# A change to a kernel

A Trainium2 kernel in Tile. Each change is traced through the code before it is run; then its result is given, and at the end why.

## The inputs

From the reference program:

~~~python
D_MODEL = 2048
BATCH = 1
SEQ = 512
DEPTH = 2
SB_HEADS = 8
SB_HEAD_DIM = 128
SB_WIDTH = SB_HEADS * SB_HEAD_DIM
POOL_WINDOWS = (2, 4, 8, 16)
POOL_GROUPS = len(POOL_WINDOWS)
POOL_WIDTH = D_MODEL - SB_WIDTH
POOL_GROUP_DIM = POOL_WIDTH // POOL_GROUPS
MIX_WIDTH = SB_WIDTH + POOL_WIDTH
EVEN_IN = 4 * SB_WIDTH + 2 * POOL_WIDTH
BLOCK_Q = 128
RWKV_HEAD_DIM = 64
RWKV_HEADS = D_MODEL // RWKV_HEAD_DIM
DECAY_LORA = 96
ICLR_LORA = 96
GN_EPS = 64e-5
L2_EPS = 1e-12
LN_EPS = 1e-5
DEEPNORM_ALPHA = (2 * DEPTH) ** 0.25
DEEPNORM_BETA = (8 * DEPTH) ** -0.25
N_EVEN = (DEPTH + 1) // 2
N_ODD = DEPTH // 2
kernel_name = "hybrid_stickbreak_pool_rwkv7"
_drawn_inputs = setup_inputs
def setup_inputs(seed: int = 0) -> dict:
    key = jax.random.key(seed)
    ks = list(jax.random.split(key, 32))
    f32 = jnp.float32
    def nrm(i, shape, scale):
        return scale * jax.random.normal(ks[i], shape, f32)
    def unif(i, shape, lo, hi):
        return jax.random.uniform(ks[i], shape, f32, lo, hi)
    D = D_MODEL
    H, N = RWKV_HEADS, RWKV_HEAD_DIM
    return {
        'x': nrm(0, (BATCH, SEQ, D), 1.0),
        'ev_w_in': nrm(1, (N_EVEN, D, EVEN_IN), D ** -0.5),
        'ev_w_pool': nrm(2, (N_EVEN, POOL_GROUPS, POOL_GROUP_DIM, POOL_GROUP_DIM), POOL_GROUP_DIM ** -0.5),
        'ev_pool_scale': 1.0 + nrm(3, (N_EVEN, POOL_WIDTH), 0.1),
        'ev_w_out': nrm(4, (N_EVEN, MIX_WIDTH, D), DEEPNORM_BETA * MIX_WIDTH ** -0.5),
        'od_mu': unif(5, (N_ODD, 6, D), 0.0, 1.0),
        'od_w_r': nrm(6, (N_ODD, D, D), D ** -0.5),
        'od_w_k': nrm(7, (N_ODD, D, D), D ** -0.5),
        'od_w_v': nrm(8, (N_ODD, D, D), D ** -0.5),
        'od_w_g': nrm(9, (N_ODD, D, D), D ** -0.5),
        'od_w0': unif(10, (N_ODD, D), -6.0, 1.0),
        'od_w1': nrm(11, (N_ODD, D, DECAY_LORA), D ** -0.5),
        'od_w2': nrm(12, (N_ODD, DECAY_LORA, D), 0.5 * DECAY_LORA ** -0.5),
        'od_a0': nrm(13, (N_ODD, D), 0.1),
        'od_a1': nrm(14, (N_ODD, D, ICLR_LORA), D ** -0.5),
        'od_a2': nrm(15, (N_ODD, ICLR_LORA, D), 0.5 * ICLR_LORA ** -0.5),
        'od_k_k': 0.85 + nrm(16, (N_ODD, D), 0.05),
        'od_k_a': 1.0 + nrm(17, (N_ODD, D), 0.05),
        'od_r_k': nrm(18, (N_ODD, H, N), 0.1),
        'od_gn_w': 1.0 + nrm(19, (N_ODD, D), 0.05),
        'od_gn_b': nrm(20, (N_ODD, D), 0.02),
        'od_w_o': nrm(21, (N_ODD, D, D), DEEPNORM_BETA * D ** -0.5),
        'ln_g': 1.0 + nrm(22, (DEPTH, D), 0.02),
        'ln_b': nrm(23, (DEPTH, D), 0.02),
    }
def setup_inputs(seed=0):
    import zlib
    import numpy as np
    out = dict(_drawn_inputs(seed))
    spreads = {}
    factors = {'ev_pool_scale': 4.506,
     'od_w1': 8.0,
     'od_w2': 8.0,
     'od_a0': 8.0,
     'od_k_k': 38.881,
     'od_k_a': 6.398,
     'od_gn_w': 7.106,
     'od_gn_b': 26.939}
    for name, (base, spread) in spreads.items():
        noise = np.random.default_rng([zlib.crc32(name.encode()), seed]).standard_normal(out[name].shape)
        drawn = base * np.exp(spread * noise) if base else spread * noise
        out[name] = __import__('jax').numpy.asarray(drawn.astype(out[name].dtype))
    for name, factor in factors.items():
        out[name] = (out[name] * factor).astype(out[name].dtype)
    return out
~~~

## The kernel

This version passes the check below. Parts that the changes do not touch are left out, as marked.

~~~python
import math
from contextlib import ExitStack
import concourse.bass as bass
import concourse.tile as tile
from concourse import mybir
from concourse.masks import make_identity
F32 = mybir.dt.float32
F32R = mybir.dt.float32r
I32 = mybir.dt.int32
AF = mybir.ActivationFunctionType
ALU = mybir.AluOpType
AX = mybir.AxisListType
PSUM = bass.MemoryType.PSUM
DRAM = bass.MemoryType.DRAM
P = 128
S = 512
D = 2048
NK = D // P
NT = S // P
ALPHA = 4.0 ** 0.25
LN_EPS = 1e-5
GN_EPS = 64e-5
L2_EPS = 1e-12
BIG = 1.0e30
PO, LA, VP, LV, GP, VJ = (13.5, 20), (8, 15), (21.5, 25), (16, 24.5), (0.5, 9), (5.5, 17)
Q14, A13, B13, A14, B14, A15, B15, Q15 = (0, 3), (0.5, 5.5), (6, 12), (0, 10), (3, 12), (0, 9), (0.5, 11.5), (0, 11.5)
class Kernel:
    def __init__(self, ctx, tc, ins, out):
        self.ctx, self.tc, self.nc = ctx, tc, tc.nc
        self.i = ins
        self.side = []
        self.out = out
    def pump(self):
        if self.side:
            self.side.pop(0)()
    def flush(self):
        while self.side:
            self.pump()
    def setup(self):
        nc, tc, ctx = self.nc, self.tc, self.ctx
        self.cst = ctx.enter_context(tc.tile_pool(name="cst", bufs=1))
        self.dram = ctx.enter_context(tc.tile_pool(name="dram", bufs=1, space=DRAM))
# ... lines 43 to 45 left out
        c.tile([P, 40], F32, name="pad0")
        ident = self.ident = c.tile([P, P], F32, name="ident")
        make_identity(nc, ident)
        self.eps = {}
        for e in (LN_EPS, GN_EPS):
            t = self.eps[e] = c.tile([P, 1], F32, name=f"eps{len(self.eps)}")
            nc.gpsimd.memset(t, e)
    def open_pools(self):
        tc = self.tc
        self.ps_ctx = self.ctx.enter_context(ExitStack())
        self.psg = self.ps_ctx.enter_context(tc.tile_pool(name="psg", bufs=4, space=PSUM))
        self.psa = self.ps_ctx.enter_context(tc.tile_pool(name="psa", bufs=4, space=PSUM))
        self.wctx = self.ctx.enter_context(ExitStack())
        self.wp = self.wctx.enter_context(tc.tile_pool(name="wp", bufs=3))
        self.ww = 1024
    def run(self):
        nc, tc = self.nc, self.tc
        self.setup()
        cp = self.lctx.enter_context(tc.tile_pool(name="cst1", bufs=1, side="right"))
        mixed, mix_ctx = self.layer0(cp)
        xhat_d = self.dram.tile([S, D], F32, name="xhat_d")
        x1_ctx = self.ctx.enter_context(ExitStack())
        xp = x1_ctx.enter_context(tc.tile_pool(name="x1", bufs=1))
        x1 = [xp.tile([P, S + 1], F32, name=f"x1_{k}") for k in range(NK)]
        for k in range(NK):
            nc.gpsimd.memset(x1[k][:, 0:1], 0.0)
        self.layer0_out(mixed, xhat_d, x1)
        mix_ctx.close()
        x1_d = self.dram.tile([S, D], F32, name="x1_d")
        mixed, y_d = self.layer1(x1, x1_ctx, xhat_d, x1_d)
        self.psg = self.ctx.enter_context(tc.tile_pool(name="psg1", bufs=4, space=PSUM))
        self.layer1_out(x1_d, mixed, y_d)
    def vectors(self):
# ... lines 79 to 103 left out
        with self.tc.tile_pool(name="vecs", bufs=len(groups)) as vp:
            for gi, (g, used) in enumerate(groups):
                t = vp.tile([P, P], F32, tag="vrow", name=f"vrow{gi}")
                for n, f, at, r in g:
                    nc.sync.dma_start(t[at:at + r, :], f)
                pt = self.psa.tile([P, 512], F32, tag="a", name=f"vps{gi}")
                nc.tensor.transpose(pt[:, :used], t[:used, :], self.ident[:used, :used])
                v = self.cst.tile([P, used], F32, name=f"vec{gi}")
# ... lines 112 to 114 left out
    def split(self, hi, lo, src, eng=None, parts=1):
        self.nc.scalar.copy(hi, src)
        n = src.shape[1] // parts
        for q in range(parts):
            sl = slice(q * n, q * n + n)
            (eng or self.nc.vector).tensor_sub(lo[:, sl], src[:, sl], hi[:, sl].bitcast(F32))
    def mm3(self, ps, ah, al, bh, bl, start, stop):
        mm = self.nc.tensor.matmul
        mm(ps, ah, bh, start=start, stop=False)
        mm(ps, ah, bl, start=False, stop=False)
        mm(ps, al, bh, start=False, stop=stop)
    def wunit(self, ap, a, b, pool=None, bufs=None, eng=None):
        pool = pool or self.wp
        ww = self.ww
        raw = self.wp.tile([P, ww], F32, tag="wraw", name="wraw", bufs=3)[:, :a * b].rearrange("p (a b) -> p a b", a=a)
        self.nc.sync.dma_start(raw, ap)
        kw = {"bufs": bufs} if bufs else {}
        hi = pool.tile([P, ww], F32R, tag="whi", name="whi", **kw)[:, :a * b].rearrange("p (a b) -> p a b", a=a)
        lo = pool.tile([P, ww], F32R, tag="wlo", name="wlo", **kw)[:, :a * b].rearrange("p (a b) -> p a b", a=a)
        self.split(hi, lo, raw, eng, a if eng else 1)
        return hi, lo
    def gemm_a(self, W, c0, xs, evac, kblocks=NK, feed=None):
        ps = [self.psg.tile([P, S], F32, tag="g", name=f"ga{n}") for n in range(2)]
# ... lines 138 to 155 left out
    def rsqrt(self, pool, v, eps, n, name, rows=P):
        nc = self.nc
        T = lambda tag, dt=F32: pool.tile([rows, n], dt, tag=tag, name=tag + name)
# ... lines 159 to 173 left out
    def rsqrt_eps(self, pool, v, eps, n, name, scale=1.0):
        nc = self.nc
        T = lambda tag: pool.tile([P, n], F32, tag=tag, name=tag + name, bufs=2)
# ... lines 177 to 190 left out
    def layer0(self, cp):
        nc, tc, i = self.nc, self.tc, self.i
        x = i["x"][0]
        W = i["ev_w_in"][0]
        xs_ctx = ExitStack()
        xp = xs_ctx.enter_context(tc.tile_pool(name="x0", bufs=1))
        xs = [xp.tile([P, 2, S], F32R, name=f"x0_{k}") for k in range(NK)]
        with tc.tile_pool(name="xload", bufs=2) as lp:
            for c in range(4):
                xc = lp.tile([P, NT, 512], F32, tag="xc", name="xc")
                nc.sync.dma_start(xc, x[:, c * 512:(c + 1) * 512].rearrange("(t p) d -> p t d", p=P))
                for kk in range(4):
                    pt = self.psa.tile([P, S], F32, tag="a", name="xT")
# ... lines 204 to 208 left out
        with tc.tile_pool(name="c1tmp", bufs=1) as tp:
            self.consts1(cp, tp)
        mixp_ctx = ExitStack()
        op = xs_ctx.enter_context(tc.tile_pool(name="o0", bufs=1))
        oh = [op.tile([P, S], F32, name=f"oh{h}") for h in range(8)]
        pl = xs_ctx.enter_context(tc.tile_pool(name="pl", bufs=1))
# ... lines 215 to 219 left out
        mp = mixp_ctx.enter_context(tc.tile_pool(name="mix0", bufs=1, side="right"))
        mixed = [mp.tile([P, 2, S], F32R, name=f"mixed{k}") for k in range(NK)]
# ... lines 222 to 232 left out
    def attention(self, ctx, W, xs, oh):
        nc, tc = self.nc, self.tc
        cp = ctx.enter_context(tc.tile_pool(name="attc", bufs=1))
        ap = ctx.enter_context(tc.tile_pool(name="att", bufs=1))
        nc.scalar.preload_act_table_set("natural_log_exp_and_others")
        msk = cp.tile([P, P], F32, name="msk")
        nc.gpsimd.memset(msk, 1.0)
        nc.gpsimd.affine_select(msk, msk, [[1, P]], ALU.is_gt, 0.0, base=0, channel_multiplier=-1)
        tmp = cp.tile([P, P], F32, name="atmp")
        tri = cp.tile([P, P], F32R, name="tri")
        ones = cp.tile([P, P], F32R, name="ones")
        mbig = cp.tile([P, P], F32R, name="mbig")
        idr = cp.tile([P, P], F32R, name="idr")
        tmp2 = cp.tile([P, P], F32, name="atmp2")
# ... lines 247 to 258 left out
        TOT = 1280
        qscale = float(128 ** -0.5)
        for hp in range(4):
            q, k, vT = {}, {}, {}
            def ev_q(n, ps):
                t = q[n] = ap.tile([P, 2, S], F32R, tag="q", name="q", bufs=2)
                nc.scalar.activation(t[:, 0, :], ps, AF.Copy, scale=qscale)
                nc.vector.scalar_tensor_tensor(t[:, 1, :], ps, qscale, t[:, 0, :].bitcast(F32), ALU.mult, ALU.subtract)
            def ev_k(n, ps):
                t = k[n] = ap.tile([P, 2, S], F32R, tag="k", name="k", bufs=2)
                self.split(t[:, 0, :], t[:, 1, :], ps)
            def ev_v(n, ps):
                t = vT[n] = ap.tile([P, S], F32, tag="vT", name="vT", bufs=2)
                nc.scalar.copy(t, ps)
# ... lines 273 to 281 left out
    def head(self, ap, q, k, vT, o, msk, tri, ones, mbig, idr, off, width, bank, bcol, boff, bw, TOT):
        nc = self.nc
        mm = nc.tensor.matmul
        vt = self.psa.tile([P, S], F32, tag="a", name="vt")
        for s in range(4):
            nc.tensor.transpose(vt[:, s * P:(s + 1) * P], vT[:, s * P:(s + 1) * P], self.ident)
        v = ap.tile([P, 2, S], F32R, tag="v", name="v", bufs=2)
        self.split(v[:, 0, :], v[:, 1, :], vt)
        z = [self.psa.tile([P, S], F32, tag="a", name=f"z{b}") for b in range(3)]
        e = ap.tile([P, TOT], F32, tag="e", name="e")
        sp = ap.tile([P, TOT], F32, tag="sp", name="sp")
# ... lines 293 to 296 left out
        zc = ap.tile([P, TOT], F32, tag="zc", name="zc")
# ... lines 298 to 306 left out
        sh = ap.tile([P, 2, TOT], F32R, tag="sh", name="sh")
        self.split(sh[:, 0, :], sh[:, 1, :], sp)
        yield
        inc = [self.psa.tile([P, S], F32, tag="a", name=f"inc{b}") for b in range(3)]
# ... lines 311 to 321 left out
        w = ap.tile([P, TOT], F32, tag="e", name="w")
        nc.scalar.activation(w, zc, AF.Exp)
        wh = ap.tile([P, 2, TOT], F32R, tag="sh", name="wh")
        self.split(wh[:, 0, :], wh[:, 1, :], w)
        yield
        po = self.psa.tile([P, S], F32, tag="a", name="po")
# ... lines 328 to 333 left out
    def gate(self, ap, ps, val, mixed):
        nc = self.nc
        th = ap.tile([P, S], F32, tag="th", name="th", bufs=2)
        nc.scalar.activation(th, ps, AF.Tanh, scale=0.5)
        nc.vector.scalar_tensor_tensor(th, th, 1.0, ps, ALU.add, ALU.mult)
        nc.vector.tensor_mul(th, th, val)
        self.split(mixed[:, 0, :], mixed[:, 1, :], th)
    def pooling(self, ap, W, xs):
        nc, tc = self.nc, self.tc
        rc = ap.tile([P, 16], F32, name="rc")
        for t in range(16):
            nc.gpsimd.memset(rc[:, t:t + 1], 1.0 / (t + 1))
        hs = ap.tile([P, 8], F32, name="hs")
        nc.vector.tensor_scalar(hs, self.vec["psc"], 0.5, None, ALU.mult)
        PAD = 16
        for g in range(4):
            win = 2 << g
            pd = {}
            def ev_u(n, ps):
                a = ap.tile([P, PAD + S], F32, tag="pa", name="pa")
                b = ap.tile([P, PAD + S], F32, tag="pb", name="pb")
                cc = ap.tile([P, PAD + S], F32, tag="pc", name="pc")
# ... lines 356 to 366 left out
                t = pd[n] = ap.tile([P, 2, S], F32R, tag="pd", name="pd", bufs=2)
# ... lines 368 to 371 left out
            for n in range(2):
                pm = self.psa.tile([P, S], F32, tag="a", name="pm")
# ... lines 374 to 376 left out
                t = ap.tile([P, S], F32, tag="ob", name="ob", bufs=2)
                nc.scalar.activation(t, pm, AF.Copy, scale=hs[:, 2 * g + n:2 * g + n + 1])
                yield t
    def proj_ln(self, ctx, W, mixed, residual, after, first=None, start=None):
        nc, tc = self.nc, self.tc
        rp = ctx.enter_context(tc.tile_pool(name="wres", bufs=1))
        sp = ctx.enter_context(tc.tile_pool(name="lns", bufs=1))
        st = [sp.tile([P, D], F32, name=f"s{t}") for t in range(NT)]
        stats = [sp.tile([P, 8, 6], F32, name=f"st{t}") for t in range(NT)]
        def unit(c0, k0, nk, w, pool=None, bufs=None):
            return self.wunit(W[k0 * P:(k0 + nk) * P, c0:c0 + w].rearrange("(k p) n -> p k n", p=P),
                              nk, w, pool, bufs)
        def evac(t, c0, w, ps):
            sl = st[t][:, c0:c0 + w]
            nc.vector.scalar_tensor_tensor(sl, residual(t, c0, w), ALPHA, ps, ALU.mult, ALU.add)
            for j in range(c0, c0 + w, 256):
                nc.vector.bn_stats(stats[t][:, j // 256, :], st[t][:, j:j + 256])
        def mms(ps, t, k, w, kk):
            tk = slice(t * P, (t + 1) * P)
            self.mm3b(ps, mixed[k][:, 0, tk], mixed[k][:, 1, tk], w[0][:, kk, :], w[1][:, kk, :], k == 0, k == NK - 1)
        for c0, wd in ((0, 512), (512, 512), (1024, 512), (1536, 256)):
# ... lines 398 to 402 left out
            ps = [self.psg.tile([P, 512], F32, tag="g", name=f"gb{t}")[:, :wd] for t in range(NT)]
# ... lines 404 to 420 left out
        for t in range(NT):
            ps = self.psg.tile([P, 512], F32, tag="g", name="gb")[:, :256]
# ... lines 423 to 425 left out
            mv = sp.tile([P, 2], F32, tag="mv", name="mv", bufs=2)
# ... lines 427 to 434 left out
    def mm3b(self, ps, ah, al, bh, bl, start, stop):
        mm = self.nc.tensor.matmul
        mm(ps, ah, bh, start=start, stop=False)
        mm(ps, al, bh, start=False, stop=False)
        mm(ps, ah, bl, start=False, stop=stop)
    def layer0_out(self, mixed, xhat_d, x1):
        nc, tc = self.nc, self.tc
        x = self.i["x"][0]
        with ExitStack() as ctx:
            xr = ctx.enter_context(tc.tile_pool(name="xres", bufs=2))
            def residual(t, c0, w):
                r = xr.tile([P, 512], F32, tag="xr", name="xr")[:, :w]
                nc.sync.dma_start(r, x[t * P:(t + 1) * P, c0:c0 + w])
                return r
            def after(t, sf, mean, rstd):
# ... lines 450 to 452 left out
                for c in range(4):
                    pt = self.psa.tile([P, 512], F32, tag="a", name="x1ps")
# ... lines 455 to 466 left out
    def consts1(self, cp, tp):
        nc = self.nc
        f = lambda n, w=P: tp.tile([P, w], F32, name="c1" + n)
        mk = self.mk = cp.tile([P, 192], F32, name="mk")
# ... lines 471 to 481 left out
        self.md = cp.tile([P, 64], F32, name="md")
        nc.vector.tensor_copy(self.md, t16)
        nc.vector.tensor_sub(t32, t32, t16)
        self.om = cp.tile([P, 2], F32, name="om")
        nc.vector.tensor_copy(self.om, t32[:, ::32])
        self.hm = cp.tile([P, 2], F32, name="hm")
# ... lines 488 to 493 left out
        self.qm = cp.tile([P, 2], F32, name="qm")
# ... lines 495 to 497 left out
        self.omu = cp.tile([P, 96], F32, name="omu")
        nc.vector.tensor_scalar(self.omu, self.vec["mu"], -1.0, 1.0, ALU.mult, ALU.add)
        self.pcs = cp.tile([P, 16, 8], F32, name="pcs")
        self.hv = {}
        for n in ("w0", "a0", "kk", "ka"):
            t = self.hv[n] = cp.tile([P, 16], F32, name="h" + n)
            nc.vector.tensor_scalar(t, self.vec[n], 0.5, None, ALU.mult)
        t = self.hv["oka"] = cp.tile([P, 16], F32, name="oka")
        nc.vector.tensor_scalar(t, self.vec["ka"], -0.5, 1.0, ALU.mult, ALU.add)
    def consts2(self, xp, kp):
        nc = self.nc
        f = lambda n, w=P: kp.tile([P, w], F32, tag="lng" if n == "bo" else "lnb", name="c2" + n)
# ... lines 510 to 513 left out
        self.bo = xp.tile([P, P], F32R, name="bor")
# ... lines 515 to 520 left out
        self.sel = kp.tile([P, 16, 32], F32R, name="selr")
        nc.vector.tensor_copy(self.sel.rearrange("p a b -> p (a b)"), sel)
        self.rst = xp.tile([P, 8, 64], F32, name="rst")
        nc.gpsimd.memset(self.rst, 1.0)
        nc.gpsimd.memset(self.rst[:, :, 0:1], 0.0)
    def mixes(self, mp, tp, x1, j, ks=range(NK), tag="mx", bufs=None):
        nc = self.nc
        for k in ks:
            m = mp.tile([P, 2, S], F32R, tag=tag, name=tag, **({"bufs": bufs} if bufs else {}))
            t = tp.tile([P, S], F32, tag="mxf", name="mxf", bufs=3)
            c = slice(j * 16 + k, j * 16 + k + 1)
            nc.scalar.activation(t, x1[k][:, 1:], AF.Copy, scale=self.omu[:, c])
            nc.vector.scalar_tensor_tensor(t, x1[k][:, :S], self.vec["mu"][:, c], t, ALU.mult, ALU.add)
            self.split(m[:, 0, :], m[:, 1, :], t)
            yield m
    def layer1(self, x1, x1_ctx, xhat_d, x1_d):
        nc, tc, i = self.nc, self.tc, self.i
        dr = self.dram
        k_d = dr.tile([16, P, S], F32, name="k_d")
        g_d = dr.tile([16, P, S], F32, name="g_d")
        rn_d = dr.tile([32, S], F32, name="rn_d")
        ar_d = dr.tile([16, P, 1024], F32, name="ar_d")
        bk_d = dr.tile([16, P, 1024], F32, name="bk_d")
        bc_d = dr.tile([16, P, S], F32, name="bc_d")
        m_d = self.m_d = dr.tile([16, P, S], F32, name="m_d")
        mp = self.lctx.enter_context(tc.tile_pool(name="mx", bufs=16, side="right"))
        hp = x1_ctx.enter_context(tc.tile_pool(name="lora", bufs=1))
        xp = x1_ctx.enter_context(tc.tile_pool(name="xx", bufs=1))
        tp = x1_ctx.enter_context(tc.tile_pool(name="l1t", bufs=1))
        def spill(dst, n, c, ps):
            t = tp.tile([P, S], F32, tag="sp", name="spill", bufs=2)
            nc.scalar.copy(t, ps)
            nc.sync.dma_start(dst[c], t)
            return t
        m, feed = [], self.mixes(mp, tp, x1, 2)
        hid, lps = {}, {}
        with tc.tile_pool(name="kph", bufs=1) as kp:
            self.consts2(xp, kp)
            ss = self.psa.tile([P, S], F32, tag="a", name="ssq")
            for nm in "wa":
                lps[nm] = self.psa.tile([P, S], F32, tag="a", name="lo" + nm)[:96, :]
            def ev_k(c, n, ps):
                p = 2 * c + n
                t = tp.tile([P, S], F32, tag="sp", name="spill", bufs=2)
# ... lines 565 to 567 left out
                sq = tp.tile([P, S], F32, tag="sp", name="sq", bufs=2)
                nc.scalar.activation(sq, ps, AF.Square, scale=self.vec["kk"][:, p:p + 1])
                sr = kp.tile([P, 2, S], F32R, tag="sqr", name="sqr", bufs=2)
                self.split(sr[:, 0, :], sr[:, 1, :], sq)
                def add():
                    for j in range(2):
                        nc.tensor.matmul(ss[:32, :], self.sel[:, p, :], sr[:, j, :],
                                         start=p == 0 and j == 0, stop=p == 15 and j == 1)
                self.side.append(add)
            ln = {}
            gate = [None, kp.tile([P, 1], F32, name="gate")]
            def token_layout(t, c):
                sl = slice(c * 512, c * 512 + 512)
                if t == 0:
                    for n, ap in (("g", i["ln_g"]), ("b", i["ln_b"])):
                        ln[n] = kp.tile([P, 512], F32, tag="ln" + n, name="ln" + n)
                        nc.sync.dma_start(ln[n], ap[0:1, sl].to_broadcast([P, 512]))
                r = kp.tile([P, 512], F32, tag="xr", name="xr", bufs=2)
                nc.sync.dma_start(r, xhat_d[t * P:(t + 1) * P, sl])
                nc.gpsimd.tensor_mul(r, r, ln["g"])
                nc.gpsimd.tensor_add(r, r, ln["b"])
                nc.sync.dma_start(x1_d[t * P:(t + 1) * P, sl], r)
            for c in range(8):
# ... lines 591 to 596 left out
                for nm, j, w in (("w", 1, i["od_w1"][0]), ("a", 4, i["od_a1"][0])):
# ... lines 598 to 600 left out
                    wr = kp.tile([P, 3, 96], F32, tag="l1r", name="l1r")[:, :nk]
                    nc.sync.dma_start(wr, w[ks[0] * P:(ks[-1] + 1) * P, :].rearrange("(k p) n -> p k n", p=P))
                    wh = kp.tile([P, 2, 3, 96], F32R, tag="l1h", name="l1h", bufs=2)[:, :, :nk]
                    self.split(wh[:, 0], wh[:, 1], wr)
                    def add(ks=ks, nm=nm, wh=wh, ml=list(self.mixes(kp, tp, x1, j, ks, "ml", 4))):
                        for kk, k in enumerate(ks):
                            self.mm3(lps[nm], wh[:, 0, kk, :], wh[:, 1, kk, :], ml[kk][:, 0, :], ml[kk][:, 1, :],
                                     k == 0, k == NK - 1)
                    self.side.append(add)
            for nm in "wa":
                assert not self.side[2:]
                h = hid[nm] = hp.tile([96, 2, S], F32R, name="hid" + nm)
                if nm == "w":
                    t = tp.tile([96, S], F32, tag="sp", name="th", bufs=2)
# ... lines 615 to 619 left out
            def ev_r(p, ps):
                pool, bufs = (tp, 2) if p in (0, 1, 12, 13) else (gp, 5)
                rt[p] = pool.tile([P, S], F32, tag="pr", name="pr", bufs=bufs)
                nc.scalar.copy(rt[p], ps)
# ... lines 624 to 627 left out
            for h in range(2):
                sl = slice(h * 256, h * 256 + 256)
                sm = kp.tile([32, 256], F32, tag="ssm", name="ssm")
# ... lines 631 to 634 left out
        with tc.tile_pool(name="gph", bufs=1) as gp:
            prs = {}
            def prep(p):
                prs[p] = self.prep(gp, p, rt[p], hid, k_d, rn_d, ar_d, bk_d, bc_d)
                next(prs[p])
# ... lines 640 to 646 left out
            def ev_g(c, n, ps):
                th = tp.tile([P, S], F32, tag="sp", name="gth", bufs=2)
                nc.scalar.activation(th, ps, AF.Tanh, scale=0.5)
                nc.vector.scalar_tensor_tensor(th, th, 1.0, ps, ALU.add, ALU.mult)
                nc.sync.dma_start(g_d[2 * c + n], th)
# ... lines 652 to 656 left out
        swp = self.lctx.enter_context(tc.tile_pool(name="swp", bufs=2, side="right"))
        ld_ctx = self.ctx.enter_context(ExitStack())
        ld = ld_ctx.enter_context(tc.tile_pool(name="ld", bufs=1, side="right"))
# ... lines 660 to 672 left out
    def prep(self, tp, p, r, hid, k_d, rn_d, ar_d, bk_d, bc_d):
        nc, i = self.nc, self.i
        CE = math.exp(-0.5) / 2
        T = lambda tag, name, shape=(P, S), bufs=1: tp.tile(list(shape), F32, tag=tag, name=name, bufs=bufs)
# ... lines 677 to 685 left out
        w2h = tp.tile([96, 2, 2, P], F32R, tag="w2h", name="w2h")
        self.split(w2h[:, 0], w2h[:, 1], w2)
        pre = []
        for j, nm in enumerate("wa"):
            ps = self.psa.tile([P, S], F32, tag="a", name="pre" + nm)
# ... lines 691 to 696 left out
        L = T("pL", "pL")
# ... lines 698 to 704 left out
        AR, BK = T("pAR", "pAR", (P, 8, 2, 64)), T("pBK", "pBK", (P, 8, 2, 64))
# ... lines 706 to 717 left out
        rk = tp.tile([P, 2, S], F32R, tag="sqr", name="rkr", bufs=2)
        self.split(rk[:, 0, :], rk[:, 1, :], r)
        yield
        pb = self.psa.tile([P, S], F32, tag="a", name="pb")
# ... lines 722 to 726 left out
    def scan(self, ctx, xv, first, mp, ld, ar_d, bk_d, bc_d, g_d, m_d):
        nc, tc, i = self.nc, self.tc, self.i
        mm = nc.tensor.matmul
        po = ctx.enter_context(tc.tile_pool(name="po", bufs=2, space=PSUM))
        pc = ctx.enter_context(tc.tile_pool(name="pc", bufs=2, space=PSUM))
        pv = ctx.enter_context(tc.tile_pool(name="pv", bufs=1, space=PSUM))
        pa = ctx.enter_context(tc.tile_pool(name="pa", bufs=2, space=PSUM))
        pi = ctx.enter_context(tc.tile_pool(name="pi", bufs=1, space=PSUM))
        y_d = self.dram.tile([NT, P, S], F32, name="y_d")
        st = ctx.enter_context(tc.tile_pool(name="set", bufs=3))
        tp = ctx.enter_context(tc.tile_pool(name="stmp", bufs=1))
# ... lines 738 to 740 left out
        aux = lambda n: pa.tile([P, S], F32, tag="a", name=n)
        uc = tp.tile([P, 16, 16], F32, name="uc")
        nc.gpsimd.memset(uc, 0.0)
        nc.gpsimd.memset(uc.rearrange("p a b -> p (a b)")[:, ::17], 1.0)
        nd2 = tp.tile([P, 16, 32], F32, name="nd2")
        nc.gpsimd.memset(nd2, 0.0)
        xsb = [tp.tile([P, 2, 64], F32, name=f"xs{j}") for j in range(2)]
        Ms = [tp.tile([P, 2, 64], F32, name=f"M{j}") for j in range(4)]
        q1z = tp.tile([P, 8, 64], F32, name="q1z")
# ... lines 750 to 753 left out
        def vproj(p):
            unit = lambda k0: self.wunit(
                Wv[k0 * P:(k0 + 4) * P, p * P:(p + 1) * P].rearrange("(k p) n -> p k n", p=P), 4, P,
                eng=nc.gpsimd if p > 1 else None)
            ws = first if p == 0 else [unit(0)]
            ps = pv.tile([P, S], F32, tag="v", name="vps")
            for k in range(NK):
                if k % 4 == 0:
                    wh, wl = ws.pop(0)
                    if k + 4 < NK and not ws:
                        ws.append(unit(k + 4))
                self.mm3(ps, wh[:, k % 4, :], wl[:, k % 4, :], xv[k][:, 0, :], xv[k][:, 1, :], k == 0, k == NK - 1)
                if k % 2 and k < NK - 1:
                    yield
            vT = sets[p]["vT"] = tp.tile([P, S], F32, tag="vT", name="vT")
            nc.scalar.copy(vT, ps)
            yield
        def gprod(p):
            s = sets[p]
            AR = s["AR"] = ld.tile([P, 8, 2, 64], F32, tag="AR", name="AR", bufs=4)
            nc.sync.dma_start(AR.rearrange("p a b c -> p (a b c)"), ar_d[p])
            BK = ld.tile([P, 8, P], F32, tag="BK", name="BK")
            nc.sync.dma_start(BK.rearrange("p a b -> p (a b)"), bk_d[p])
            yield
            Z = s["Z"] = [st.tile([P, 8, P], F32, tag=f"Z{h}", name=f"Z{h}", bufs=4) for h in range(2)]
            for b in range(2):
                g = [aux("g").rearrange("p (c n) -> p c n", c=4) for _ in range(2)]
                for c in range(4):
                    for h in range(2):
                        mm(g[h][:, c, :], BK[half[h], 4 * b + c, :],
                           AR[half[h], 4 * b + c].rearrange("p a b -> p (a b)"), start=True, stop=True)
                    if c == 1:
                        yield
                for h in range(2):
                    mk = self.mk[:, 64 * (p % 2):64 * (p % 2) + P]
                    nc.vector.tensor_mul(Z[h][:, 4 * b:4 * b + 4, :], g[h], mk.unsqueeze(1).to_broadcast([P, 4, P]))
                yield
            BT = s["BT"] = st.tile([P, 8, P], F32, tag="BT", name="BT")
            for b in range(2):
                g = aux("bt")
                for c in range(4):
                    nc.tensor.transpose(g[:, c * P:(c + 1) * P], BK[:, 4 * b + c, :], self.ident)
                nc.scalar.copy(BT[:, 4 * b:4 * b + 4, :], g.rearrange("p (c n) -> p c n", c=4))
                yield
        def vprep(p):
            s = sets[p]
            bv = s["bv"] = tp.tile([P, S], F32, tag="bv", name="bv", bufs=3)
            nc.sync.dma_start(bv, bc_d[p])
            for q in range(4):
                nc.gpsimd.tensor_mul(bv[:, q * P:q * P + P], s["vT"][:, q * P:q * P + P], bv[:, q * P:q * P + P])
            RS = s["RS"] = st.tile([P, 8, 2, 64], F32, tag="RS", name="RS", bufs=3)
            nc.gpsimd.memset(RS[half[p % 2]], 0.0)
            yield
            g = aux("vt")
            for t in range(4):
                nc.tensor.transpose(g[:, t * P:(t + 1) * P], s["vT"][:, t * P:(t + 1) * P], self.ident)
            g5 = g.rearrange("p (t h n) -> p t h n", t=4, h=2)
            for par, rows in ((0, lo), (1, hi)):
                nc.scalar.copy(RS[half[1 - p % 2], par::2], g5[rows])
            yield
        def lanes(p):
            for q in range(4):
                r, c = slice(32 * q, 32 * q + 32), slice(32 * (q % 2), 32 * (q % 2) + 32)
                b = slice(64 * (p % 2) + c.start, 64 * (p % 2) + c.stop)
                nc.gpsimd.tensor_mul(nd2[r, :, :16].rearrange("p t (b c) -> p c b t", b=2),
                                     sets[p]["Z"][q // 2][b, :, b].rearrange("p c (b t) -> p c b t", b=2),
                                     self.md[b, c].rearrange("p (b t) -> p b t", b=2)
                                     .unsqueeze(1).to_broadcast([32, 8, 2, 16]))
            lt = tp.tile([P, 16, 32], F32, tag="i3", name="lt")
            nc.vector.transpose(lt.rearrange("p a b -> p (a b)"), nd2.rearrange("p a b -> p (a b)"))
            la = tp.tile([P, 16, 16], F32, tag="i4", name="la")
            nc.vector.tensor_add(la, lt[:, :, :16], lt[:, :, 16:])
            pr = tp.tile([P, 16, 16], F32, tag="i5", name="pr")
            yield
            for t in range(1, 16):
                q = pr[:, :t, :t]
                nc.vector.tensor_mul(q, uc[:, :t, :t], la[:, t, :t].unsqueeze(1).to_broadcast([P, t, t]))
                nc.vector.tensor_reduce(uc[:, :t, t], q, AX.X, ALU.add)
                yield
            U = sets[p]["U"] = st.tile([P, 8, 64], F32, tag="U", name="U", bufs=3)
            DT = sets[p]["DT"] = tp.tile([P, 8, 64], F32, tag="DT", name="DT")
            e = tp.tile([P, 16, 2, 16], F32, tag="i3", name="e")
            for h in range(2):
                nc.scalar.activation(e[:, :, h, :], uc, AF.Copy, scale=self.hm[:, h:h + 1])
            tb = tp.tile([P, 16, 32], F32, tag="i0", name="tb")
            nc.vector.transpose(tb.rearrange("p a b -> p (a b)"), e.rearrange("p a h b -> p (a h b)"))
            for h in range(2):
                nc.scalar.activation(DT[:, :, 32 * h:32 * h + 32].rearrange("p c (b t) -> p c b t", b=2),
                                     tb[:, :, :16].rearrange("p t (b c) -> p c b t", b=2),
                                     AF.Copy, scale=self.qm[:, h:h + 1])
            yield
            nc.vector.transpose(U.rearrange("p a b -> p (a b)"), DT.rearrange("p a b -> p (a b)"))
            yield
        def levels(p):
            U, DT = (sets[p][n] for n in ("U", "DT"))
            ev = lambda t: t.rearrange("p c (b z t) -> p c b z t", b=2, z=2)[:, :, :, 0, :]
            od = lambda t: t.rearrange("p c (b z t) -> p c b z t", b=2, z=2)[:, :, :, 1, :]
            b2 = lambda g: g.rearrange("p c (b t) -> p c b t", b=2)
            N1 = tp.tile([P, 8, 64], F32, tag="N1", name="N1")
            Z, own, odd = sets[p]["Z"], p % 2, 64 * (p % 2)
            nc.scalar.copy(N1[half[1 - own]], Z[1 - own][half[own], :, odd:odd + 64])
            N = [N1, N1]
            N[own] = Z[own][:, :, odd:odd + 64]
            yield
            def prod(name, L, R, K=0, n=64, m=0):
                g = pi.tile([P, 8, 32], F32, tag="i", name=name)
                for c in range(8):
                    for h in range(2):
                        kr, mr = slice(64 * h + K, 64 * h + K + n), slice(64 * h + m, 64 * h + m + n)
                        mm(g[mr, c, :], L[h][kr, c, 64 - n:64] if L is N else L[kr, c], R[kr, c], start=True, stop=True)
                return g
            g = b2(prod("q1", N, ev(DT)))
            for b in range(2):
                nc.scalar.activation(q1z[:, :, 32 * b:32 * b + 16], g[:, :, b, :], AF.Copy, scale=self.om[:, b:b + 1])
            yield
            g = pi.tile([P, 8, 32], F32, tag="i", name="c1")
            for c in range(8):
                for h in range(2):
                    mm(g[64 * h:64 * h + 48, c, :], q1z[half[h], c, :48], od(U)[half[h], c], start=True, stop=True)
            for h in range(2):
                r = slice(64 * h, 64 * h + 48)
                nc.vector.tensor_add(od(U)[r], od(U)[r], b2(g)[r])
            UT = tp.tile([P, 8, 32], F32, tag="UT", name="UT")
            nc.vector.transpose(UT, U[:, :, :32])
            yield
            g = prod("q2", N, UT, 0, 32, 32)
            q2 = tp.tile([P, 8, 32], F32, tag="q2", name="q2")
            for h in range(2):
                r = slice(64 * h + 32, 64 * h + 64)
                nc.scalar.copy(q2[r], g[r])
            yield
            g = prod("c2", q2, U[:, :, 32:], 32, 32, 0)
            for h in range(2):
                r = slice(64 * h, 64 * h + 32)
                nc.vector.tensor_add(U[r, :, 32:], U[r, :, 32:], g[r])
            yield
        def chain(p):
            s = sets[p]
            AR, RS, U, BT, Z = (s[n] for n in ("AR", "RS", "U", "BT", "Z"))
            O = s["O"] = tp.tile([P, 4, 2, 64], F32, tag="O", name="O", bufs=3)
            own = p % 2
            a, r = half[own], half[1 - own]
            M = None
            for c in range(8):
                xo = pc.tile([P, 2, 64], F32, tag="c", name="xo")
# ... lines 899 to 910 left out
                sa = po.tile([P, 2, 64], F32, tag="o", name="sa")
# ... lines 912 to 915 left out
                if c < 7:
                    s1 = po.tile([P, 64], F32, tag="o", name="s1")
# ... lines 918 to 920 left out
                    if c:
                        m0 = tp.tile([P, 2, 64], F32, tag="m0", name="m0", bufs=2)
# ... lines 923 to 936 left out
                M = Mn
                yield True
        def post(p):
            s = sets[p]
            gt = tp.tile([P, S], F32, tag="ldg", name="ldg")
            nc.sync.dma_start(gt, g_d[p])
            O = s["O"].rearrange("p t h n -> p (t h) n")
            sm = tp.tile([P, 8], F32, tag="gs", name="gs")
# ... lines 945 to 948 left out
            sq = tp.tile([P, 8, 64], F32, tag="pt", name="gsq")
# ... lines 950 to 955 left out
            yield
            g = aux("ot")
            for t in range(4):
                nc.tensor.transpose(g[:, t * P:(t + 1) * P], s["O"][:, t].rearrange("p h n -> p (h n)"), self.ident)
            m = tp.tile([P, S], F32, tag="pt", name="gm")
            nc.scalar.activation(m, g, AF.Identity, scale=self.vec["gw"][:, p:p + 1], bias=self.vec["gb"][:, p:p + 1])
# ... lines 962 to 966 left out
            else:
                t = mixed[p] = mp.tile([P, 2, S], F32R, tag="mx", name="mixed")
                self.split(t[:, 0, :], t[:, 1, :], m)
            yield
        ys = {}
        wo = {}
        def units(*ks):
            for k in ks:
                tag = "AR,Z0,Z1,AR,Z0,Z1,BT,RS,AR,Z0,Z1,BT,RS,BK,AR,Z0".split(",")[k]
                pool = ld if tag in ("AR", "BK") else st
                w = pool.tile([P, 2, S], F32R, tag=tag, name="wo", bufs=1 if k == 13 else 4 if tag[-1] in "R01" and tag != "RS" else 3)
                raw = self.wp.tile([P, S], F32, tag="wraw", name="wraw", bufs=3)
                nc.sync.dma_start(raw, Wo[k * P:(k + 1) * P, 0:512])
                self.split(w[:, 0, :], w[:, 1, :], raw)
                if k not in mixed:
                    kk = [q for q in (k, k + 1) if q < 13]
                    ml = ld.tile([P, 2, S], F32, tag="BK", name="ml")
                    for n, q in enumerate(kk):
                        nc.sync.dma_start(ml[:, n, :], m_d[q])
                        mixed[q] = mp.tile([P, 2, S], F32R, tag="mx", name="mixed")
                        self.split(mixed[q][:, 0, :], mixed[q][:, 1, :], ml[:, n, :])
                wo[k] = w
                yield
        def project(*tks):
            for t, k in tks:
                if t not in ys:
                    pool, tag = ((pv, "v"), (pa, "a"), (pi, "i"), (po, "o"))[t]
                    ys[t] = pool.tile([P, S], F32, tag=tag, name=f"y{t}")
                tk = slice(t * P, (t + 1) * P)
                self.mm3b(ys[t], mixed[k][:, 0, tk], mixed[k][:, 1, tk], wo[k][:, 0, :], wo[k][:, 1, :], k == 0, k == NK - 1)
                yield
        def both(*ks):
            return [(t, k) for k in ks for t in range(2)]
        def run(*gens):
            for g in gens:
                for _ in g:
                    pass
        todo = []
        def plan(base, g, n, a, b):
            todo.extend((base + a + (b - a) * q / n, len(todo), g) for q in range(n))
        def slot(at, chains):
            todo.sort(key=lambda x: x[0])
            for q in range(12):
                live = list(chains)
                with tc.high_priority(offset=400):
                    while live:
                        live = [c for c in live if not next(c)]
                while todo and todo[0][0] < at + q + 1:
                    next(todo.pop(0)[2])
        def hurry(g):
            while True:
                with tc.high_priority(offset=400):
                    if next(g, g) is g:
                        return
                yield
        def plan_pair(base, q, skip=0):
            gp = gprod(q)
            next(gp)
            plan(base, gp, 6, *GP)
            plan(base, hurry(lanes(q)) if q == 15 else lanes(q), 18, *LA)
            plan(base, hurry(levels(q)) if q == 15 else levels(q), 5, *LV)
            plan(base, vproj(q), 8, *VJ)
            plan(base, vprep(q), 2, *VP)
        v, gp = vproj(0), gprod(0)
        next(gp)
        for q in range(3):
            next(v)
        run(gp)
        la = lanes(0)
        for q in range(16):
            next(la)
            if q % 2:
                next(v, None)
        g1, v = gprod(1), vproj(1)
        next(g1)
        run(la)
        for q in range(6):
            next(g1)
            if q % 2:
                next(v)
        run(vprep(0))
        la, l0 = lanes(1), levels(0)
        for q in range(10):
            if q % 2 == 0:
                next(l0, None)
            if q < 6:
                next(la)
            if q % 2:
                next(v)
        run(l0)
        plan(-12, la, 12, 12, LA[1])
        plan(-12, levels(1), 5, *LV)
        plan(-12, vprep(1), 2, *VP)
        A = None
        for p in range(-1, 16):
# ... lines 1062 to 1064 left out
            if 0 <= p < 15:
                plan(at, post(p), 6, *PO)
            if p == 13:
                plan(at, units(0, 1, 2), 3, *A13)
                plan(at, project(*both(0, 1, 2)), 6, *B13)
            if p == 14:
                plan(at, units(3, 4, 5, 6, 7), 5, *A14)
                plan(at, project(*both(3, 4, 5, 6, 7)), 10, *B14)
                plan(at, project(*[(2, k) for k in range(3)]), 3, *Q14)
            if p == 15:
                plan(at, units(8, 9, 10, 11, 12, 13), 6, *A15)
                plan(at, project(*both(8, 9, 10, 11, 12, 13)), 12, *B15)
                plan(at, project(*[(2, k) for k in range(3, 10)]), 7, *Q15)
            B = chain(p + 1) if p < 15 else None
            slot(at, [c for c in (A, B) if c])
            A = B
        assert not todo
        g = post(15)
        for _ in range(4):
            next(g)
        run(units(14, 15), project(*[(2, k) for k in range(10, 14)], *[(3, k) for k in range(8)]))
        next(g)
        run(project(*[(3, k) for k in range(8, 14)], *[(t, 14) for t in range(NT)]), g, project(*[(t, 15) for t in (3, 0, 1, 2)]))
        for t in (3, 0, 1, 2):
            y = tp.tile([P, S], F32, tag="bv" if t < 3 else "vT", name="y", bufs=3 if t < 3 else 1)
            nc.scalar.copy(y, ys[t])
            nc.sync.dma_start(y_d[t], y)
        return mixed, y_d
    def layer1_out(self, x1_d, mixed, y_d):
        nc, tc, i = self.nc, self.tc, self.i
        with ExitStack() as ctx:
            rp = ctx.enter_context(tc.tile_pool(name="res1", bufs=6))
            rp.tile([P, 112], F32, name="pad1", bufs=1)
            wp = ctx.enter_context(tc.tile_pool(name="wp1", bufs=2))
            bv = {}
            def start(c0):
                if c0 == 1024:
                    self.wp, self.ww = wp, 1024
                    for n, ap in (("g1", i["ln_g"][1:2]), ("b1", i["ln_b"][1:2])):
                        t = bv[n] = rp.tile([P, D], F32, name="ln" + n, bufs=1)
                        nc.sync.dma_start(t, ap.to_broadcast([P, D]))
            def residual(t, c0, w):
                r = rp.tile([P, 512], F32, tag="xr", name="xr")[:, :w]
                nc.sync.dma_start(r, x1_d[t * P:(t + 1) * P, c0:c0 + w])
                return r
            def after(t, sf, mean, rstd):
# ... lines 1111 to 1118 left out
                nmr = rp.tile([P, 1], F32, tag="nmr", name="nmr", bufs=2)
# ... lines 1120 to 1130 left out
            def first(t):
                y = rp.tile([P, 512], F32, tag="y", name="y", bufs=2)
                nc.sync.dma_start(y, y_d[t])
                return y
            self.proj_ln(ctx, i["od_w_o"][0], mixed, residual, after, first, start)
def build(tc, ins, out):
    with ExitStack() as ctx:
        k = Kernel(ctx, tc, ins, out)
        k.run()
_INS = ["x", "ev_w_in", "ev_w_pool", "ev_pool_scale", "ev_w_out", "od_mu", "od_w_r", "od_w_k", "od_w_v", "od_w_g",
        "od_w0", "od_w1", "od_w2", "od_a0", "od_a1", "od_a2", "od_k_k", "od_k_a", "od_r_k", "od_gn_w", "od_gn_b",
        "od_w_o", "ln_g", "ln_b"]
def kernel(**inputs):
# ... lines 1144 to 1148 left out
    for name in _INS:
        a = np.ascontiguousarray(inputs[name])
        arrays[f"in_{name}"] = a
        aps[name] = nc.dram_tensor(f"in_{name}", a.shape, mybir.dt.from_np(a.dtype), kind="ExternalInput").ap()
    out = nc.dram_tensor("out_0", (1, S, D), F32, kind="ExternalOutput").ap()
# ... lines 1154 to 1158 left out
~~~

## The check

Each version is built for the chip and then run in the instruction-level simulator with its race detector on. The run must end, and the outputs must be finite and agree with the reference within bounds. A version can fail by a data race, a semaphore race, a deadlock, NaN or inf, wrong values, a read of memory that it has not written, or a refusal by the build. The simulator fills memory that was never written with NaN and refuses most reads of bytes that still belong to an earlier tile. Tile gives a tile its slot at its first write; tiles of one tag take their slots in the order in which the code first writes them, while other ready work may be reordered; a deadlock over slots is found when the kernel is built.

## Change 1, to the kernel above

~~~diff
--- before.py
+++ after.py
@@ -22,7 +22,7 @@
 GN_EPS = 64e-5
 L2_EPS = 1e-12
 BIG = 1.0e30
-PO, LA, VP, LV, GP, VJ = (13.5, 20), (8, 15), (21.5, 25), (16, 24.5), (0.5, 9), (5.5, 17)
+PO, LA = (13.5, 20), (4.5, 17)
 Q14, A13, B13, A14, B14, A15, B15, Q15 = (0, 3), (0.5, 5.5), (6, 12), (0, 10), (3, 12), (0, 9), (0.5, 11.5), (0, 11.5)
 class Kernel:
     def __init__(self, ctx, tc, ins, out):
@@ -763,7 +763,7 @@
                     if k + 4 < NK and not ws:
                         ws.append(unit(k + 4))
                 self.mm3(ps, wh[:, k % 4, :], wl[:, k % 4, :], xv[k][:, 0, :], xv[k][:, 1, :], k == 0, k == NK - 1)
-                if k % 2 and k < NK - 1:
+                if k < NK - 1:
                     yield
             vT = sets[p]["vT"] = tp.tile([P, S], F32, tag="vT", name="vT")
             nc.scalar.copy(vT, ps)
@@ -775,6 +775,13 @@
             BK = ld.tile([P, 8, P], F32, tag="BK", name="BK")
             nc.sync.dma_start(BK.rearrange("p a b -> p (a b)"), bk_d[p])
             yield
+            BT = s["BT"] = st.tile([P, 8, P], F32, tag="BT", name="BT", bufs=4)
+            for b in range(2):
+                g = aux("bt")
+                for c in range(4):
+                    nc.tensor.transpose(g[:, c * P:(c + 1) * P], BK[:, 4 * b + c, :], self.ident)
+                nc.scalar.copy(BT[:, 4 * b:4 * b + 4, :], g.rearrange("p (c n) -> p c n", c=4))
+                yield
             Z = s["Z"] = [st.tile([P, 8, P], F32, tag=f"Z{h}", name=f"Z{h}", bufs=4) for h in range(2)]
             for b in range(2):
                 g = [aux("g").rearrange("p (c n) -> p c n", c=4) for _ in range(2)]
@@ -787,13 +794,6 @@
                 for h in range(2):
                     mk = self.mk[:, 64 * (p % 2):64 * (p % 2) + P]
                     nc.vector.tensor_mul(Z[h][:, 4 * b:4 * b + 4, :], g[h], mk.unsqueeze(1).to_broadcast([P, 4, P]))
-                yield
-            BT = s["BT"] = st.tile([P, 8, P], F32, tag="BT", name="BT")
-            for b in range(2):
-                g = aux("bt")
-                for c in range(4):
-                    nc.tensor.transpose(g[:, c * P:(c + 1) * P], BK[:, 4 * b + c, :], self.ident)
-                nc.scalar.copy(BT[:, 4 * b:4 * b + 4, :], g.rearrange("p (c n) -> p c n", c=4))
                 yield
         def vprep(p):
             s = sets[p]
@@ -974,7 +974,7 @@
             for k in ks:
                 tag = "AR,Z0,Z1,AR,Z0,Z1,BT,RS,AR,Z0,Z1,BT,RS,BK,AR,Z0".split(",")[k]
                 pool = ld if tag in ("AR", "BK") else st
-                w = pool.tile([P, 2, S], F32R, tag=tag, name="wo", bufs=1 if k == 13 else 4 if tag[-1] in "R01" and tag != "RS" else 3)
+                w = pool.tile([P, 2, S], F32R, tag=tag, name="wo", bufs=1 if k == 13 else 3 if tag == "RS" else 4)
                 raw = self.wp.tile([P, S], F32, tag="wraw", name="wraw", bufs=3)
                 nc.sync.dma_start(raw, Wo[k * P:(k + 1) * P, 0:512])
                 self.split(w[:, 0, :], w[:, 1, :], raw)
@@ -1019,31 +1019,31 @@
                     if next(g, g) is g:
                         return
                 yield
+        def at_(base, g, *where):
+            todo.extend((base + x, len(todo), g) for x in where)
         def plan_pair(base, q, skip=0):
             gp = gprod(q)
             next(gp)
-            plan(base, gp, 6, *GP)
+            at_(base, gp, 1.6, 1.7, 3.1, 3.2, 4.1, 4.2)
             plan(base, hurry(lanes(q)) if q == 15 else lanes(q), 18, *LA)
-            plan(base, hurry(levels(q)) if q == 15 else levels(q), 5, *LV)
-            plan(base, vproj(q), 8, *VJ)
-            plan(base, vprep(q), 2, *VP)
+            at_(base, hurry(levels(q)) if q == 15 else levels(q), 17.5, 18.1, 21.1, 22.1, 24.1)
+            at_(base, vproj(q), *[x + 0.1 * n + 0.1 for x, m in ((5, 3), (7, 2), (8, 3), (11, 3), (13, 2), (14, 3)) for n in range(m)])
+            at_(base, vprep(q), 17.4, 19.5)
         v, gp = vproj(0), gprod(0)
         next(gp)
-        for q in range(3):
+        for q in range(7):
             next(v)
         run(gp)
         la = lanes(0)
         for q in range(16):
             next(la)
-            if q % 2:
-                next(v, None)
+            next(v, None)
         g1, v = gprod(1), vproj(1)
         next(g1)
         run(la)
         for q in range(6):
             next(g1)
-            if q % 2:
-                next(v)
+            next(v)
         run(vprep(0))
         la, l0 = lanes(1), levels(0)
         for q in range(10):
@@ -1051,12 +1051,11 @@
                 next(l0, None)
             if q < 6:
                 next(la)
-            if q % 2:
-                next(v)
+            next(v)
         run(l0)
         plan(-12, la, 12, 12, LA[1])
-        plan(-12, levels(1), 5, *LV)
-        plan(-12, vprep(1), 2, *VP)
+        at_(-12, levels(1), 17.5, 18.1, 21.1, 22.1, 24.1)
+        at_(-12, vprep(1), 17.4, 19.5)
         A = None
         for p in range(-1, 16):
             at = 12 * (p + 1)
~~~

### Trace

1. The hunks, in order.
 - Constants: `LA` becomes (4.5, 17). `VP`, `LV`, `GP` and `VJ` go.
 - `vproj`: a yield after every k below 15 (PSUM tag "v", SBUF tag "vT").
 - `gprod`: the `BT` block moves ahead of `Z`, and tag "BT" gets 4 slots (PSUM tag "a", SBUF tags BT, Z0, Z1).
 - `units`: a `wo` tile under "BT" also gets 4.
 - `at_` and `plan_pair`: explicit times for gprod, levels, vproj and vprep.
 - Prologue: 7 steps of `vproj(0)`, then one vproj step per trip; `levels(1)` and `vprep(1)` go through `at_`.

2. Do the generator counts agree?
 - `vproj` yields for k=0..14 and once after the copy, 16 in all. `at_` gives 3+2+3+3+2+3 = 16.
 - `vproj(0)` gets 7, then up to 16 through `next(v, None)`, so it finishes. `vproj(1)` gets 6+10 = 16.
 - `gprod` yields 1+2+4 = 7: one `next(gp)` plus six times. `g1` gets one plus six.
 - `lanes` yields 1+15+1+1 = 18; `lanes(1)` gets 6+12.
 - `levels` yields five times (N1, q1z, UT, q2, c2) and has five times. `vprep` yields twice and has two.
 All counts agree.

3. Names and operands. In `gprod` the transposes read `BK`, whose DMA is in the first resume, so the moved block has its data. They write PSUM through `aux`, and ScalarE copies PSUM to SBUF. No operand changes its kind. The fourth BT slot costs 8*128*4 = 4096 bytes per partition; the whole total cannot be formed from the printed lines.

4. The base time of `plan_pair` stands in left-out lines (1062 to 1064), but printed lines fix it. Pair 1 is planned by hand with base -12, in `plan(-12, la, ...)`, and `chain(p + 1)` first runs at `at = 12 * (p + 1)`. Thus chain(q) starts at 12q, and pair 1 has 24 units from base to chain start. The same spacing gives base 12(q-2): 0 for pair 2, 156 for pair 15. A base 12 later for pair 15 would put its old last `levels` step (16+8.5*4/5 = 22.8) at 190.8, beyond chain(15)'s start at 180, so 156 is the consistent one.

5. Slot lifetimes with that base b, where chain(q) spans b+24 to b+48.
 - BT(q) is written at b+1.6; BT(q+4) comes at b+49.6, after chain(q).
 - Z(q+4) is first written at b+51.2, also after. RS(q+3) comes at b+53.4 and U(q+3) at about b+52.3; both are after b+48.
 - BK(q+1) comes at b+12, and BK(q) is last read at b+4.2.
 - vT(q) is written at b+14.3, read at b+17.4 and b+19.5, and replaced at b+26.3.
 - DT(q) is written at about b+15.6, last read at b+18.1, and replaced at about b+27.6.
 - bv(q+3) is requested at b+53.4, while post(q) runs from b+49.5 to about b+54.9. Its reader is in left-out lines. A late reader only delays that DMA, since nothing in post(q) needs bv(q+3).

6. Do neighbouring lanes collide on `uc` and `nd2`? lanes(q) ends at 4.5+12.5*17/18 = 16.31, and lanes(q+1) begins at 16.5. At the start, lanes(1) takes its last resume at -12+12+5*11/12 = 4.58, after lanes(2)'s first at 4.5. That last resume only transposes `DT` into `U`; lanes(2)'s first writes `nd2`, `lt` and `la`. These do not meet.

7. Is levels' last step now too late for the chain? It moves to b+24.1. In `slot`, chains advance before the work below `at + q + 1`, so chain(q)'s first step is traced before c2 adds into `U[r, :, 32:]`. Whether that step reads U is in left-out lines of `chain`, so nothing is claimed from it. The later chunks c=1..7 still come after the c2 add in the trace, and their reads of U must follow it.

8. The PSUM tag "i" remains. The pool is `pi`, `bufs=1`. `levels` takes it for q1, c1, q2 and c2. `project` takes it too: `((pv, "v"), (pa, "a"), (pi, "i"), (po, "o"))[t]` with t=2 is `pi`, tag "i". Who writes first for pair 15?
 - `plan(at, project(*[(2, k) for k in range(3)]), 3, *Q14)` at p=14 has at=180 and Q14=(0, 3): times 180, 181, 182. The matmul at 180.0 is the first write of `ys[2]`.
 - levels(15), base 156, now has times 173.5, 174.1, 177.1, 178.1 and 180.1. The last is resume 5, whose `prod("c2", ...)` takes a new `g` in `pi`.
 - `todo.sort(key=lambda x: x[0])` puts 180.0 before 180.1, and both run in the q=0 trip of `slot(180, ...)`.
 Before the change the last levels step stood at 156+22.8 = 178.8, ahead of `ys[2]`.

9. Can c2 get a slot anyway? Tiles of one tag are first written in code order, so `ys[2]` takes the only slot once q2's `g` is released. `hurry` raises c2's priority, but does not move its first write ahead of an earlier tile of the tag. `ys[2]` is released only after its last reader, `nc.scalar.copy(y, ys[t])` at the very end. That copy follows the matmuls for k=14 and k=15.
 - `mixed[15]` comes from `post(15)`, which reads `O` of chain(15).
 - chain(15) reads U(15) for c=1..7 after the c2 add.
 - That add, `nc.vector.tensor_add(U[r, :, 32:], U[r, :, 32:], g[r])`, reads the c2 tile, which waits for the slot of `ys[2]`.
 The circle is closed: c2, U(15), chain(15), post(15), `mixed[15]`, `ys[2]`, c2. No other "i" slot exists.

10. The other accumulators, briefly. `ys[0]` in `pv` is first written at 168+6 = 174, and vproj(15) ends at 170.3, so it is clear. `ys[1]` takes one of the two "a" slots at about 175; `aux` keeps the other, as gprod(15) ended at 160.2 and vprep(15) needs one at 175.5. `ys[3]` takes a "po" slot only after the chains. For Z0, wo1 is written at about 170.2, after Z0(15) at 159.2, with Z0(12) finished. Only tag "i" closes a circle.

11. Weighing. The counts, rotations and moved BT block hold on the printed lines. The possible early read of U in chain's first step is unseen and would be met later, at run time. The slot cycle over `pi` follows from times and the tag order, independent of engine timing, and is found while the kernel is built. The remaining doubt is the left-out call of `plan_pair`, whose base step 4 fixes indirectly. The forecast is a deadlock over the single "i" slot between `ys[2]` and levels(15)'s c2.

Verdict before the run: it deadlocks (chance of passing: 5 in 100).

### Result

The version deadlocked.

~~~text
DeadlockException: Deadlock detected!
Tile ldg_18221 (needed by I-18222, InstDMACopy from kernel.py::942) is waiting for a slot of tag 'ldg' (without tag= or offset=, a tile's tag is its name) of pool 'stmp' (bufs=1); all of that tag's slots are held by ldg_17955.
Tile c2_17927 (needed by I-17928, InstMatmult from kernel.py::863) is waiting for a slot of tag 'i' of pool 'pi' (bufs=1); all of that tag's slots are held by y2_17923.
Tile ml_18261 (needed by I-18262, InstDMACopy from kernel.py::985) is waiting for a slot of tag 'BK' of pool 'ld' (bufs=1); all of that tag's slots are held by ml_18200.
Tile wo_18195 (needed by I-18198, InstTensorCopy from kernel.py::116) is waiting for a slot of tag 'AR' of pool 'ld' (bufs=4); all of that tag's slots are held by AR_16632, AR_17086, wo_17574, wo_17918.
Tile wraw_18294 (needed by I-18295, InstDMACopy from kernel.py::979) is waiting for a slot of tag 'wraw' (without tag= or offset=, a tile's tag is its name) of pool 'swp' (bufs=3); all of that tag's slots are held by wraw_18196, wraw_18226, wraw_18257.
Tile wo_18225 (needed by I-18228, InstTensorCopy from kernel.py::116) is waiting for a slot of tag 'Z0' of pool 'set' (bufs=4); all of that tag's slots are held by Z0_16753, Z0_17207, wo_17629, wo_17977.
Tile wo_18256 (needed by I-18259, InstTensorCopy from kernel.py::116) is waiting for a slot of tag 'Z1' of pool 'set' (bufs=4); all of that tag's slots are held by Z1_16754, Z1_17208, wo_17683, wo_18034.
If the tiles on a line above must be live at the same time, raise bufs= for their tag or give some of them another tag.
  line 1153, in kernel: with tile.TileContext(nc) as tc:
~~~

## Trying a fix

Steps 8 and 9 found it: `c2_17927` waits for tag 'i' of `pi` (bufs=1), held by `y2_17923`, first written at 180.0 against c2's 180.1. A repair must put levels' last step before 180; moving 24.1 also settles step 7's doubt, which delaying Q14 would not.

~~~diff
--- before.py
+++ after.py
@@ -1027,5 +1027,5 @@
             at_(base, gp, 1.6, 1.7, 3.1, 3.2, 4.1, 4.2)
             plan(base, hurry(lanes(q)) if q == 15 else lanes(q), 18, *LA)
-            at_(base, hurry(levels(q)) if q == 15 else levels(q), 17.5, 18.1, 21.1, 22.1, 24.1)
+            at_(base, hurry(levels(q)) if q == 15 else levels(q), 17.5, 18.1, 21.1, 22.1, 23.1)
             at_(base, vproj(q), *[x + 0.1 * n + 0.1 for x, m in ((5, 3), (7, 2), (8, 3), (11, 3), (13, 2), (14, 3)) for n in range(m)])
             at_(base, vprep(q), 17.4, 19.5)
@@ -1055,5 +1055,5 @@
         run(l0)
         plan(-12, la, 12, 12, LA[1])
-        at_(-12, levels(1), 17.5, 18.1, 21.1, 22.1, 24.1)
+        at_(-12, levels(1), 17.5, 18.1, 21.1, 22.1, 23.1)
         at_(-12, vprep(1), 17.4, 19.5)
         A = None
~~~

For pair 15 the last step falls at 156+23.1 = 179.1, so c2 takes and frees the single 'i' slot before `ys[2]` at 180.0. Every pair's add into U is then also traced before its chain starts. Counts and space stay the same. Chance of passing: 88 in 100.

The patched version passed the check.

The pass confirms that tracing c2 ahead of `ys[2]` breaks the slot cycle; the patch cures it, though not run on a chip. "must put levels' last step before 180" is too strong: starting `Q14` after 180.1 would also break the slot cycle. Pairs 1 to 14 give up 24.1 without meeting `ys[2]`. Neither hunk ran alone, and whether step 7's order was harmful rests on left-out lines.

## Why change 1 failed

The deciding rule comes from the stated check: one tag's slots are handed out in the order in which the code first writes its tiles, and priority does not change that. A long-lived accumulator that leaves its tag no other slot, as `ys[2]` does on tag "i", must therefore be first written after the last tile of that tag on which its own release depends. Before change 1, `*LV` placed the last `levels` step early enough to protect this order.

On a chip. The build stops while the instructions are being ordered, so no program exists and nothing reaches a chip.

The trace in hindsight. The forecast was right, by the right cause. Steps 8 and 9 decided it, and both hold.

Step 4 drew the `plan_pair` base from printed lines, since the call itself is left out. The message agrees with it, because y2 was created before c2. Step 7's doubt about chain's first step is not settled by the runs shown here: change 1 stopped in the build, and the patched version traces the c2 add before the chain starts. The patched version's pass also supports steps 5, 6 and 10, whose positions it leaves as they were, apart from the last `levels` step.

To carry over. When a schedule is re-timed by position numbers, look for tags on which long-lived accumulators can hold every slot, and check that no tile on which their release depends is first written after them on that tag. Here that was the last pair, where the accumulator's release depends on the delayed work.
